# A change to a kernel

A Trainium2 kernel in raw Bass. Each change is traced through the code before it is run; then its result is given, and at the end why.

## The inputs

From the reference program:

~~~python
D_MODEL = 1024
BATCH = 1
SEQ = 2048
DEPTH = 1
DEC_BATCH = 8
DEC_SEQ = 16
PAST_LEN = 128
CHUNK = 64
D_MIX = D_MODEL
D_A = D_MIX // 2
D_B = D_MIX - D_A
N_GROUPS_A = 4
GROUP_DIM_A = D_A // N_GROUPS_A
GMLP_CHUNK = 128
N_HEADS_B = 8
HEAD_DIM_B = D_B // N_HEADS_B
LEFT_CHUNKS = 8
BAND = (LEFT_CHUNKS + 1) * CHUNK
MAX_REL = 128
N_REL = 2 * MAX_REL + 1
D_IN = 3 * D_A + 4 * D_B
ALPHA = (2 * DEPTH) ** 0.25
BETA = (8 * DEPTH) ** -0.25
LN_EPS = 1e-5
kernel_name = "hybrid_gmlp_bandattn_stream_step"
_drawn_inputs = setup_inputs
def setup_inputs(seed: int = 0) -> dict:
    key = jax.random.key(seed)
    ks = jax.random.split(key, 13)
    kv_past = min(LEFT_CHUNKS * CHUNK, PAST_LEN)
    def nrm(k, shape):
        return jax.random.normal(k, shape, jnp.float32)
    return {
        'x_prompt': nrm(ks[0], (BATCH, SEQ, D_MODEL)),
        'x_sample': nrm(ks[1], (DEC_BATCH, DEC_SEQ, D_MODEL)),
        'cache_k': nrm(ks[2], (DEPTH, DEC_BATCH, kv_past, N_HEADS_B, HEAD_DIM_B)),
        'cache_v': nrm(ks[3], (DEPTH, DEC_BATCH, kv_past, N_HEADS_B, HEAD_DIM_B)),
        'w_in': nrm(ks[4], (DEPTH, D_MODEL, D_IN)) * (D_MODEL ** -0.5),
        'w_sgu': nrm(ks[5], (DEPTH, N_GROUPS_A, GMLP_CHUNK, GMLP_CHUNK)) * (GMLP_CHUNK ** -0.5),
        'b_sgu': 1.0 + 0.1 * nrm(ks[6], (DEPTH, N_GROUPS_A, GMLP_CHUNK)),
        'ln_v_g': 1.0 + 0.1 * nrm(ks[7], (DEPTH, D_A)),
        'ln_v_b': 0.02 * nrm(ks[8], (DEPTH, D_A)),
        'rel_bias': 0.2 * nrm(ks[9], (DEPTH, N_HEADS_B, N_REL)),
        'w_out': nrm(ks[10], (DEPTH, D_MIX, D_MODEL)) * (D_MIX ** -0.5 * BETA),
        'ln_g': 1.0 + 0.1 * nrm(ks[11], (DEPTH, D_MODEL)),
        'ln_b': 0.02 * nrm(ks[12], (DEPTH, D_MODEL)),
    }
def setup_inputs(seed=0):
    import zlib
    import numpy as np
    out = dict(_drawn_inputs(seed))
    spreads = {}
    factors = {'b_sgu': 4.051, 'ln_v_b': 2.957, 'rel_bias': 8.0, 'ln_b': 2.906}
    for name, (base, spread) in spreads.items():
        noise = np.random.default_rng([zlib.crc32(name.encode()), seed]).standard_normal(out[name].shape)
        drawn = base * np.exp(spread * noise) if base else spread * noise
        out[name] = __import__('jax').numpy.asarray(drawn.astype(out[name].dtype))
    for name, factor in factors.items():
        out[name] = (out[name] * factor).astype(out[name].dtype)
    return out
~~~

## The kernel

This version passes the check below. Parts that the changes do not touch are left out, as marked.

~~~python
import numpy as np
import concourse.bass as bass
from concourse import mybir
from contextlib import ExitStack
P = 128
D = 1024
KC = D // P
SEQ = 2048
SB, SN = 8, 16
T = SEQ + SB * SN
TILES = T // P
PTILES = SEQ // P
GRP = 4
HD = 64
HEADS = 8
PAST = 128
SKEYS = PAST + SN
WIN = 640
CLIP = 128
REL = 6 * P
KEEP = 512
NEAR = 320
CHUNKS = [(0, 512), (512, 512), (1024, 384), (1408, 384), (1792, 384)]
NCH = len(CHUNKS)
PIECES = [(0, k0, k0 + 1) for k0 in range(KC)] + [(c, k0, k0 + 2) for c in range(1, NCH) for k0 in range(0, KC, 2)]
PIECES_OF = [[m for m, (c, _, _) in enumerate(PIECES) if c == n] for n in range(NCH)]
ALPHA = 2.0 ** 0.25
EPS = 1e-5
QSCALE = -(HD ** -0.5)
MASKED = 3.0e38
KR = 6
TAIL = 4
IDLE_PRODUCTS = 9
GROUPS = [("z", 0), ("z", 1)] + [("va", g) for g in range(GRP)]
# ... lines 35 to 37 left out
NGROUPS = len(GROUPS)
SINGLE = range(6, 24)
V_FIRST = 24
SLOT = [4, None, 0, 1, 2, 3, 4, 0, 1, 2, 3, 4, 0, 1, 2, 3, 4, 0, 1, 2, 0, 1, 3, 4, 0, 1, 2, 3]
LOADED_BEFORE = [SLOT[2:i].count(s) for i, s in enumerate(SLOT)]
LOADS_IN = {i: [i + 2] for i in SINGLE}
LOADS_IN.update({6: [7, 8], 22: [24, 25, 26], 23: [27]})
SPLITS_IN = {(i, 2): [i + 1] for i in SINGLE}
SPLITS_IN.update({(23, 0): [24], (23, 1): [25], (23, 2): [26], (23, 3): [27]})
V_EARLY = 12
def projections():
    events = [("chunk", i, c) for c in range(NCH) for i in range(2)]
    events += [("va", t) for t in range(TILES)]
    events += [("chunk", i, c) for i in SINGLE for c in range(NCH)]
    return events + [("v", t) for t in range(TILES)]
EVENTS = projections()
DONE = {event: n + 1 for n, event in enumerate(EVENTS)}
# ... lines 55 to 64 left out
BANK, BANK_USED = banks()
def stores():
    place, count, turn = {}, [0] * 4, 0
# ... lines 68 to 81 left out
STAGED, STORES = stores()
OPENING_STORES = [len(range(s, 2 * NCH, 4)) for s in range(4)]
STORES_BEFORE_V = [STORES[0], STORES[1], STAGED["v", 0][0][1], STAGED["v", 1][0][1]]
def counted(kinds):
    out = {}
    for event in EVENTS:
        if event[0] == "chunk" and GROUPS[event[1]][0] in kinds:
            out[event] = len(out) + 1
    return out
HANDED = counted(("z", "za", "q", "k"))
U_COUNT = counted(("u",))
ZA_COUNT = counted(("za",))
def key_tiles(t):
    return min(t, 4) + 1
UNITS = [(t, p) for t in range(PTILES) for p in range(GRP)]
NU = len(UNITS)
def turned_copies(u):
    n = key_tiles(UNITS[u][0])
    return (n > 4) + (2 if u % 2 and n >= 4 else 1)
def before(count):
    out = [0]
    for u in range(NU):
        out.append(out[-1] + count(u))
    return out
COPIES_BEFORE = before(turned_copies)
TURNED_BEFORE = before(lambda u: 4 if key_tiles(UNITS[u][0]) > 4 else 2)
V_CYCLES = TILES - V_EARLY
CYCLES = V_CYCLES + 2 * TILES
START = [V_CYCLES + 2 * n for n in range(TILES)]
STORE = [START[n] + (3 if n < TILES - TAIL else 2) for n in range(TILES)]
X_LOAD = [V_CYCLES, V_CYCLES] + [STORE[n - 2] for n in range(2, TILES)]
POOL_TILES = TILES - TAIL
SLOTS = 6
STREAM_IN = [V_CYCLES + 2 + 2 * b for b in range(SB)]
def at_cycle(cycle, later):
    return [b for b in range(SB) if STREAM_IN[b] + later == cycle]
def key_runs(t):
    if t == 2:
        return [(0, 1, 0), (0, 3, P)]
    if t < 4:
        return [(0, t + 1, 0)]
    first = (t - 4) % KR
    n = min(5, KR - first)
    n = 3 if n == 5 else n
    return [(first, n, 512 - n * P), ((first + n) % KR, 5 - n, 512)]
def score_columns(t):
    return (key_runs(t)[0][2], 512 if t == 2 else key_tiles(t) * P)
def skewed(s_skew, heads, queries, past, keys):
    first = WIN - 1 - past
    flat = s_skew.rearrange("h i m -> h (i m)")[heads, first:first + queries * REL]
    return flat.rearrange("h (i m) -> i h m", m=REL)[:, :, 0:keys]
def hybrid_stream_step(nc, x, x_t, w_all, w_o, w_sgu, b_sgu, ln_v_g, ln_v_b, rel_rev, ln_g, ln_b,
                       cache_k, cache_v, y_out, v_all, k_tail, gv_out):
    f32, f32r = mybir.dt.float32, mybir.dt.float32r
    ALU = mybir.AluOpType
    ACT = mybir.ActivationFunctionType
    ctx = ExitStack()
    with ctx:
        def dram(name, shape, dt=f32):
            return nc.dram_tensor(name, shape, dt).ap()
        def sem(name):
            return ctx.enter_context(nc.semaphore(name))
# ... lines 144 to 151 left out
        def at(name, offset, shape, dt=f32):
            return nc.alloc_sbuf_tensor_at(name, [P, *shape], dt, offset=base + offset)
        x_at = [2 * KC * 4 * t0 for t0, _ in CHUNKS]
# ... lines 155 to 161 left out
        u_at, here = here, here + 4 * T
# ... lines 163 to 176 left out
        ident = at("ident", here + 4096, [P])
# ... lines 178 to 181 left out
        slab = ctx.enter_context(nc.sbuf_tensor("slab", [P, (here + base - nc.sbuf_base) // 4], f32))
        q = [at(f"q{s}", x_at[0] + 4096 * s, [2 * GRP, P], f32r) for s in range(2)]
        k = at("k", x_at[0] + 8192, [2 * GRP, KR * P], f32r)
        bias = at("bias", x_at[1], [2 * NEAR + HEADS * NEAR])
        prob = [at(f"prob{s}", x_at[1] + 12800 + 2560 * s if s < 5 else u_at + 5120, [WIN]) for s in range(SLOTS)]
        pt = [at("pt0", x_at[1] + 27136, [10, P]), at("pt1", u_at, [10, P])]
        low, den, rden = (at(name, x_at[1] + 32256 + 64 * j, [SLOTS + 1]) for j, name in enumerate(("low", "den", "rden")))
        stats_o = at("stats_o", x_at[1] + 32448, [12])
# ... lines 190 to 208 left out
        pts, prob_s = at("pts", st_at, [2, P]), at("prob_s", st_at + 1024, [SKEYS])
        ysb = at("ysb", st_at + 4096, [GRP, P])
        vnew = at("vnew", st_at + 6144, [512])
        s_out = ctx.enter_context(nc.psum_tensor("s_out", [P, 3, 512], f32))
        s_one = ctx.enter_context(nc.psum_tensor("s_one", [P, 2, 512], f32))
        pt_both = ctx.enter_context(nc.psum_tensor("pt_ps", [P, 2, 8, HD], f32))
        o_ps = ctx.enter_context(nc.psum_tensor("o_ps", [P, 512], f32))
        s_ps = [s_out[:, 0:2].rearrange("p a b -> p (a b)"), s_one[:].rearrange("p a b -> p (a b)")]
        out_ps = s_out[:, 2]
        fifth_ps = s_out[:, 1:3, P:2 * P]
        bank = [s_ps[0][:, 0:512], s_ps[0][:, 512:1024], s_ps[1][:, 0:512], s_ps[1][:, 512:1024],
                pt_both[:, 0].rearrange("p g t -> p (g t)")]
        mix_ps = [o_ps[:], out_ps]
        const_ready = sem("const_ready")
        zeroed = sem("zeroed")
        par_loaded = sem("par_loaded")
# ... lines 225 to 269 left out
        biased = sem("biased")
# ... lines 271 to 273 left out
        turned = sem("turned")
        pt_copied = sem("pt_copied")
# ... lines 276 to 280 left out
        out_read = sem("out_read")
# ... lines 282 to 303 left out
        s_turned = sem("s_turned")
        s_copied = sem("s_copied")
# ... lines 306 to 309 left out
        def w_high(i):
            return big_w[:, 0] if SLOT[i] is None else ring[:, SLOT[i], 0]
        def w_low(i):
            return big_w[:, 1] if SLOT[i] is None else ring[:, SLOT[i], 1]
        def w_raw(i):
            return big_raw[:] if SLOT[i] is None else raw[SLOT[i]][:]
        def piece(m):
            c, k0, k1 = PIECES[m]
            return c, (slice(None), slice(k0, k1), slice(None))
        def slot(unit, h):
            return (2 * unit + h) % SLOTS
        def out_bank(half):
            return s_ps[0][:, 0:512] if V_CYCLES + half > NU // 2 and half % 2 else out_ps
        def out_free(half):
            return half - 1 if V_CYCLES + half > NU // 2 else half
        def has_fifth(unit):
            return 0 <= unit < NU and key_tiles(UNITS[unit][0]) > 4
        def closes_tile(unit):
            return 0 <= unit < NU and UNITS[unit][1] == GRP - 1
        block = ctx.enter_context(nc.Block())
        @block.sync
        def _(sp):
            for m in range(len(PIECES)):
                c, held = piece(m)
                t0, n = CHUNKS[c]
                sp.dma_start(x_raw[c][held], x_t[:, held[1], t0:t0 + n]).then_inc(x_loaded[m], 16)
            def store_chunk(i, c):
                kind, g = GROUPS[i]
# ... lines 338 to 356 left out
            def load_mixb(m):
                g, c = divmod(m, NCH)
                t0, n = CHUNKS[c]
                sp.dma_start(mixb[m % 2][:, 0:n], s_mix[g, :, t0:t0 + n]).then_inc(mixb_loaded[m % 2], 16)
# ... lines 361 to 403 left out
            def store_v(t):
                (s, _), (b, used) = STAGED["v", t][0], BANK["v", t]
                sp.wait_ge(evac[b], used + 1)
                sp.dma_start(v_all[t * P:t * P + P, :], st[s][:]).then_inc(st_stored[s], 16)
# ... lines 408 to 412 left out
            def load_v(t):
                s, before = STAGED["v", t][0]
                sp.wait_ge(st_stored[s], 16 * (before + 1))
                sp.dma_start(v[t % KR][:], v_all[t * P:t * P + P, :]).then_inc(v_loaded[t % 2], 16)
            def load_z(t):
                sp.dma_start(z[t % 2][:], s_z[:, :, t * P:t * P + P].rearrange("g c t -> c g t")).then_inc(z_loaded[t % 2], 16)
            def load_y(n):
                if n >= 2:
                    sp.wait_ge(out_done, 2 * n - 2)
                sp.dma_start(yr[n % 2][:, 0:GRP, :], s_y[:, :, n * P:n * P + P].rearrange("k c t -> c k t")).then_inc(y_loaded[n % 2], 16)
            def load_x(n):
                if n >= 2:
                    sp.wait_ge(r_stored[n % 2], 16 * (n // 2))
                sp.dma_start(r[n % 2][:], x[n * P:n * P + P, :]).then_inc(r_loaded[n % 2], 16)
            def load_wo(j):
                h, k0 = j // 4, 2 * (j % 4)
                sp.dma_start(wo_raw[h][:, k0:k0 + 2, :], w_o[h, :, k0:k0 + 2, :]).then_inc(wo_loaded[j], 16)
            def load_keys(b):
                sp.dma_start(kt[:, :, 0:PAST], cache_k[b, :, :, :]).then_inc(k_loaded, 16)
            def load_values(b):
                sp.dma_start(vc[:], cache_v[b, :, :]).then_inc(vs_loaded, 16)
                sp.dma_start(vnew[0:SN, :], v_all[SEQ + b * SN:SEQ + b * SN + SN, :]).then_inc(vs_loaded, 16)
# ... lines 435 to 450 left out
            for cycle in range(CYCLES + 2):
# ... lines 452 to 458 left out
                    load_z(1)
                if 1 <= cycle < V_CYCLES:
                    store_v(V_EARLY + cycle - 1)
                if cycle == START[0] - 3:
                    sp.wait_ge(proj_done, DONE["v", 13])
                    for j in range(4):
                        load_wo(j)
# ... lines 466 to 596 left out
        def _(act):
            def load_z_w(i, j):
                k_j = slice(2 * j, 2 * j + 2)
                act.dma_start(w_raw(i)[:, k_j, :], w_all[i, :, k_j, :]).then_inc(z_w_loaded[i][j], 16)
            def z_high(i, j):
                k_j = slice(2 * j, 2 * j + 2)
                act.wait_ge(z_w_loaded[i][j], 16)
                nc.scalar.activation(w_high(i)[:, k_j, :], w_raw(i)[:, k_j, :], ACT.Copy).then_inc(z_w_high, 1)
            def load_w(i):
                act.dma_start(w_raw(i), w_all[i, :, :, :]).then_inc(w_loaded[SLOT[i]], 16)
            def high(i):
                act.wait_ge(w_loaded[SLOT[i]], 16 * LOADED_BEFORE[i] + 16)
                nc.scalar.activation(w_high(i), w_raw(i), ACT.Copy).then_inc(wh_done, 1)
# ... lines 610 to 648 left out
            def copy_v(t):
                (s, stored), (b, _) = STAGED["v", t][0], BANK["v", t]
                act.wait_ge(proj_done, DONE["v", t])
                act.wait_ge(st_stored[s], 16 * stored)
                nc.scalar.activation(st[s][:], bank[b], ACT.Copy).then_inc(evac[b], 1)
# ... lines 654 to 696 left out
            def copy_turned(unit):
                if not 0 <= unit < NU:
                    return
                n = key_tiles(UNITS[unit][0])
                if n > 4:
                    act.wait_ge(turned, TURNED_BEFORE[unit] + 2)
                    held = pt[unit % 2][:, 8:10, :].rearrange("p g (h t) -> p h g t", h=2)
                    nc.scalar.activation(held, fifth_ps.rearrange("p h (g t) -> p h g t", g=2), ACT.Copy).then_inc(pt_copied, 1)
                act.wait_ge(turned, TURNED_BEFORE[unit + 1])
                if unit == 1:
                    act.wait_ge(ya_full, GRP * NCH)
                m = min(8, 2 * n)
                at_m = [slice(0, 4), slice(4, 8)] if unit % 2 and n >= 4 else [slice(0, m)]
                for blocks in at_m:
                    held = pt[unit % 2][:, blocks, :].rearrange("p g (h t) -> p h g t", h=2)
                    nc.scalar.activation(held, pt_both[:, :, blocks, :], ACT.Copy).then_inc(pt_copied, 1)
            def exponent(unit, h):
                if not 0 <= unit < NU:
                    return
                n = score_columns(UNITS[unit][0])[1]
                s = slot(unit, h)
                act.wait_ge(biased, 2 * unit + h + 1)
                nc.scalar.activation(prob[s][:, 0:n], prob[s][:, 0:n], ACT.Exp, bias=low[:, s:s + 1], scale=-1.0,
                                     accum_out=den[:, s:s + 1]).then_inc(expd, 1)
            def stream_exponent(b):
                act.wait_ge(s_biased, b + 1)
                nc.scalar.activation(prob_s[:], prob_s[:], ACT.Exp, bias=low[:, SLOTS:SLOTS + 1], scale=-1.0,
                                     accum_out=den[:, SLOTS:SLOTS + 1]).then_inc(s_expd, 1)
            def place_stream(b):
                at_b = slice(b * SN, b * SN + SN)
                if b == 0:
                    act.wait_ge(qd_zero, 1)
                else:
                    act.wait_ge(s_scored, b)
                nc.scalar.activation(kt[:, :, PAST:SKEYS], ks[:, :, at_b], ACT.Copy).then_inc(q_ready, 1)
                nc.scalar.activation(qd[0:HD, :, 0:SN], qs[0:HD, :, at_b], ACT.Copy).then_inc(q_ready, 1)
                nc.scalar.activation(qd[HD:P, :, SN:2 * SN], qs[HD:P, :, at_b], ACT.Copy).then_inc(q_ready, 1)
            def copy_stream(b):
                if b == 0:
                    act.wait_ge(st_stored[0], 16 * STORES[0])
                else:
                    act.wait_ge(s_weighed, b)
                act.wait_ge(s_turned, 2 * (b + 1))
                past, new = (pt_both[:, half].rearrange("p g t -> p (g t)")[:, 0:P] for half in range(2))
                nc.scalar.activation(pts[:, 0, :], past, ACT.Copy).then_inc(s_copied, 1)
                nc.scalar.activation(pts[0:SN, 1, :], new[0:SN], ACT.Copy).then_inc(s_copied, 1)
            def keep_sums(b):
                act.wait_ge(s_weighed, b + 1)
                nc.scalar.activation(so[:], o_ps[:, 0:P], ACT.Copy).then_inc(so_kept, 1)
            def y_high_part(n):
                act.wait_ge(y_loaded[n % 2], 16 * (n // 2 + 1))
                if n < PTILES:
                    act.wait_ge(gated, n + 1)
                    nc.scalar.activation(yh[n % 2][:], yr[n % 2][:], ACT.Copy).then_inc(y_high, 1)
                else:
                    act.wait_ge(ys_ready, 2 * SB)
                    nc.scalar.activation(yh[n % 2][:, GRP:KC, :], ysb[:], ACT.Copy)
                    nc.scalar.activation(yh[n % 2][:, 0:GRP, :], yr[n % 2][:, 0:GRP, :], ACT.Copy).then_inc(y_high, 1)
            def centre(n):
                act.wait_ge(shifted, n + 1)
                nc.scalar.activation(r[n % 2][:], r[n % 2][:], ACT.Identity, bias=shift[n % 2][:],
                                     scale=rstd[n % 2][:]).then_inc(centred, 1)
            for cycle in range(CYCLES):
                copy_turned(2 * cycle - 3)
                exponent(2 * cycle - 1, 0)
                copy_turned(2 * cycle - 2)
                exponent(2 * cycle - 1, 1)
                for h in range(2):
                    exponent(2 * cycle, h)
                for b in at_cycle(cycle, 0):
                    stream_exponent(b)
                if 1 <= cycle < V_CYCLES:
                    copy_v(V_EARLY + cycle - 1)
                for n in range(TILES):
                    if START[n] - 2 == cycle:
                        y_high_part(n)
                for b in at_cycle(cycle, 2):
                    keep_sums(b)
                for n in range(POOL_TILES):
                    if START[n] + 2 == cycle:
                        centre(n)
                for b in at_cycle(cycle, -1):
                    place_stream(b)
                for b in at_cycle(cycle, 1):
                    copy_stream(b)
                if cycle == V_CYCLES - 1:
                    copy_v(V_EARLY + cycle)
        @block.vector
        def _(dve):
# ... lines 786 to 790 left out
            def low_part(i):
                dve.wait_ge(wh_done, i - 1)
                nc.vector.tensor_tensor(w_low(i), w_raw(i), w_high(i).bitcast(f32),
                                        ALU.subtract).then_inc(w_ready, 1)
# ... lines 795 to 904 left out
            def add_stream_bias(b):
                if b == 0:
                    dve.wait_ge(sbias_loaded, 16 * HEADS)
                    dve.wait_ge(st_stored[0], 16 * STORES[0])
                else:
                    dve.wait_ge(s_turned, 2 * b)
                dve.wait_ge(s_scored, b + 1)
                dve.nop(nofuse=True)
                nc.vector.tensor_tensor_reduce(out=prob_s[:], in0=s_ps[0][:, 0:SKEYS], in1=sbias[:], scale=1.0,
                                               scalar=MASKED, op0=ALU.add, op1=ALU.min,
                                               accum_out=low[:, SLOTS:SLOTS + 1]).then_inc(s_biased, 1)
            def normalise(unit, h):
                if not 0 <= unit < NU:
                    return
                t, _ = UNITS[unit]
                lo, n = P if t == 2 else 0, score_columns(t)[1]
                s, count = slot(unit, h), 2 * unit + h + 1
                dve.wait_ge(expd, count)
                nc.vector.reciprocal(rden[:, s:s + 1], den[:, s:s + 1]).then_inc(rden_ready, 1)
                dve.wait_ge(rden_ready, count)
                nc.vector.tensor_scalar(prob[s][:, lo:n], prob[s][:, lo:n], rden[:, s:s + 1], None,
                                        ALU.mult).then_inc(normed, 1)
            def normalise_stream(b):
                dve.wait_ge(s_expd, b + 1)
                nc.vector.reciprocal(rden[:, SLOTS:SLOTS + 1], den[:, SLOTS:SLOTS + 1]).then_inc(s_rden_ready, 1)
                dve.wait_ge(s_rden_ready, b + 1)
                nc.vector.tensor_scalar(prob_s[:], prob_s[:], rden[:, SLOTS:SLOTS + 1], None, ALU.mult).then_inc(s_normed, 1)
            def gate(t):
                dve.wait_ge(z_loaded[t % 2], 16 * (t // 2 + 1))
                if t >= 2:
                    dve.wait_ge(out_done, 2 * t - 2)
                dve.wait_ge(weighed, GRP * (t + 1))
                nc.vector.scalar_tensor_tensor(out=yr[t % 2][:, GRP:KC, :],
                                               in0=o_ps[:].rearrange("p (g t) -> p g t", g=GRP), scalar=0.5,
                                               in1=z[t % 2][:], op0=ALU.mult, op1=ALU.mult).then_inc(gated, 1)
            def gate_stream(b):
                at_b = slice(b * SN, b * SN + SN)
                dve.wait_ge(zs_loaded, 16)
                if b == 0:
                    dve.wait_ge(st_stored[2], 16 * STORES[2])
                dve.wait_ge(so_back, b + 1)
                o = o_ps[:, P:2 * P].rearrange("p (g t) -> p g t", g=GRP)
                for h in range(2):
                    rows = slice(HD * h, HD * h + HD)
                    nc.vector.scalar_tensor_tensor(out=ysb[rows, :, at_b], in0=o[rows, :, SN * h:SN * h + SN],
                                                   scalar=0.5, in1=zs[rows, :, at_b], op0=ALU.mult,
                                                   op1=ALU.mult).then_inc(ys_ready, 1)
            def residual(n, h):
                at_h = slice(512 * h, 512 * h + 512)
                if h == 0:
                    dve.wait_ge(r_loaded[n % 2], 16 * (n // 2 + 1))
                dve.wait_ge(out_done, 2 * n + h + 1)
                nc.vector.scalar_tensor_tensor(out=r[n % 2][:, at_h], in0=r[n % 2][:, at_h], scalar=ALPHA,
                                               in1=out_bank(2 * n + h), op0=ALU.mult, op1=ALU.add).then_inc(out_read, 1)
            def statistics(n, h):
                at_h = slice(512 * h, 512 * h + 512)
                dve.wait_ge(out_read, 2 * n + h + 1)
                nc.vector.bn_stats(stats_o[:, 6 * h:6 * h + 6], r[n % 2][:, at_h]).then_inc(half_stats, 1)
# ... lines 963 to 969 left out
            def finish(n):
# ... lines 971 to 976 left out
                for part in range(2):
                    at_d = slice(D // 2 * part, D // 2 * (part + 1))
                    nc.vector.scalar_tensor_tensor(out=r[n % 2][:, at_d], in0=r[n % 2][:, at_d], scalar=rstd[n % 2][:],
                                                   in1=offset[:, at_d], op0=ALU.mult, op1=ALU.add).then_inc(last_ready, 1)
            def biases(unit):
                if unit < NU:
                    for h in range(2):
                        add_bias(unit, h)
            def y_low_part(n):
                dve.wait_ge(y_high, n + 1)
                if n < PTILES:
                    nc.vector.tensor_tensor(yl[n % 2][:], yr[n % 2][:], yh[n % 2][:].bitcast(f32),
                                            ALU.subtract).then_inc(y_split, 1)
                else:
                    nc.vector.tensor_tensor(yl[n % 2][:, GRP:KC, :], ysb[:], yh[n % 2][:, GRP:KC, :].bitcast(f32), ALU.subtract)
                    nc.vector.tensor_tensor(yl[n % 2][:, 0:GRP, :], yr[n % 2][:, 0:GRP, :],
                                            yh[n % 2][:, 0:GRP, :].bitcast(f32), ALU.subtract).then_inc(y_split, 1)
            for cycle in range(CYCLES):
                biases(2 * cycle)
                if closes_tile(2 * cycle - 3):
                    gate(UNITS[2 * cycle - 3][0])
                for b in at_cycle(cycle, 0):
                    add_stream_bias(b)
                for n in range(TILES):
                    if START[n] - 1 == cycle:
                        y_low_part(n)
                for unit in (2 * cycle - 1, 2 * cycle):
                    for h in range(2):
                        normalise(unit, h)
                for b in at_cycle(cycle, 0):
                    normalise_stream(b)
                n, h = divmod(cycle - V_CYCLES, 2)
                if n >= 0:
                    residual(n, h)
                for b in at_cycle(cycle, 2):
                    gate_stream(b)
                biases(2 * cycle + 1)
                if n >= 0:
# ... lines 1015 to 1020 left out
        def _(pe):
# ... lines 1022 to 1036 left out
            def project_tile(kind, t, k0, k1):
                b, used = BANK[kind, t]
                c = max(n for n in range(NCH) if CHUNKS[n][0] <= t * P)
                cols = slice(t * P - CHUNKS[c][0], t * P - CHUNKS[c][0] + P)
                if k0 == 0:
                    if t == 0:
                        pe.wait_ge(w_ready, (6 if kind == "va" else NGROUPS) - 2)
                    if used:
                        pe.wait_ge(evac[b], used)
                out = bank[b].rearrange("p (g t) -> p g t", g=GRP)
                for kc in range(k0, k1):
                    for a, (xx, side) in enumerate(((xh[c], 0), (xh[c], 1), (xl[c], 0))):
                        last = nc.tensor.matmul(out, xx[:, kc, cols], ring[:, 0:GRP, side, kc, :],
                                                start=kc == 0 and a == 0, stop=kc == KC - 1 and a == 2)
                if k1 == KC:
                    last.then_inc(proj_done, 1)
# ... lines 1053 to 1094 left out
            def scores(unit):
                if unit >= NU:
                    return
                t, p = UNITS[unit]
                if p == 0:
                    pe.wait_ge(qk_loaded[t % 2], 32 * (t // 2 + 1))
                if unit == 0:
                    for b in (0, 2):
                        pe.wait_ge(evac[b], BANK_USED[b])
                if (t, p) == (4, 0):
                    for b in (1, 3):
                        pe.wait_ge(evac[b], BANK_USED[b])
                if unit > 0:
                    pe.wait_ge(biased, 2 * unit)
                if has_fifth(unit - 3):
                    pe.wait_ge(pt_copied, COPIES_BEFORE[unit - 3] + 1)
                for b in at_cycle(unit // 2, 0):
                    if unit % 2:
                        pe.wait_ge(s_biased, b + 1)
                runs = key_runs(t)
                for first, count, at_c in runs:
                    for i, (a, c) in enumerate(((0, 0), (0, 1), (1, 0))):
                        for h in range(2):
                            rows = slice(HD * h, HD * h + HD)
                            last = nc.tensor.matmul(s_ps[h][:, at_c:at_c + count * P], q[t % 2][rows, a * GRP + p, :],
                                                    k[rows, c * GRP + p, first * P:(first + count) * P],
                                                    start=i == 0, stop=i == 2)
                            if i == 2 and first == runs[-1][0] and at_c == runs[-1][2]:
                                last.then_inc(scored, 1)
            def stream_scores(b, cycle):
                pe.wait_ge(k_loaded, 16 * (b + 1))
                pe.wait_ge(q_ready, 3 * (b + 1))
                pe.wait_ge(biased, min(4 * cycle + 1, 2 * NU))
                for p in range(GRP):
                    last = nc.tensor.matmul(s_ps[0][2 * SN * p:2 * SN * (p + 1), 0:SKEYS], qd[:, p, :], kt[:, p, :],
                                            start=True, stop=True)
                last.then_inc(s_scored, 1)
            def turn(unit, halves_out):
                if not 0 <= unit < NU:
                    return
                t, _ = UNITS[unit]
                nk = key_tiles(t)
                pe.wait_ge(normed, 2 * unit + 2)
                if has_fifth(unit):
                    pe.wait_ge(biased, min(2 * (unit + 2) + 1, 2 * NU))
                    pe.wait_ge(out_read, halves_out)
                    for h in range(2):
                        for half in range(2):
                            rows = slice(HD * half, HD * half + HD)
                            last = nc.tensor.transpose(fifth_ps[:, half, HD * h:HD * h + HD],
                                                       prob[slot(unit, h)][rows, 4 * P:5 * P], ident[rows, rows])
                            if h == 1:
                                last.then_inc(turned, 1)
                if unit == 0:
                    pe.wait_ge(evac[4], BANK_USED[4])
                else:
                    pe.wait_ge(pt_copied, COPIES_BEFORE[unit])
                for b in at_cycle((unit + 1) // 2, 1):
                    if unit % 2:
                        pe.wait_ge(s_copied, 2 * (b + 1))
                lo, blocks = P if t == 2 else 0, min(8, 2 * nk)
                for i in range(blocks):
                    b, h = i // 2, i % 2
                    for half in range(2):
                        rows = slice(HD * half, HD * half + HD)
                        last = nc.tensor.transpose(pt_both[:, half, i, :], prob[slot(unit, h)][rows, lo + b * P:lo + (b + 1) * P],
                                                   ident[rows, rows])
                        if i == blocks - 1:
                            last.then_inc(turned, 1)
            def turn_stream(b, cycle):
                pe.wait_ge(s_normed, b + 1)
                pe.wait_ge(pt_copied, COPIES_BEFORE[2 * cycle - 1])
                past, new = (pt_both[:, half].rearrange("p g t -> p (g t)")[:, 0:P] for half in range(2))
                nc.tensor.transpose(past, prob_s[:, 0:PAST], ident[:]).then_inc(s_turned, 1)
                nc.tensor.transpose(new[0:SN], prob_s[:, PAST:SKEYS], ident[:]).then_inc(s_turned, 1)
            def weigh(unit):
                if not 0 <= unit < NU:
                    return
                t, p = UNITS[unit]
                nk = key_tiles(t)
                if p == 0:
                    if t:
                        pe.wait_ge(gated, t)
                    else:
                        pe.wait_ge(mixed, TILES)
                    streams = len([b for b in range(SB) if STREAM_IN[b] + 2 <= 2 * t + 1])
                    if streams:
                        pe.wait_ge(ys_ready, 2 * streams)
                    pe.wait_ge(v_loaded[t % 2], 16 * (t // 2 + 1))
                pe.wait_ge(pt_copied, COPIES_BEFORE[unit] + (nk > 4) + 1)
                for b in range(nk):
                    if b == 2:
                        pe.wait_ge(pt_copied, COPIES_BEFORE[unit + 1])
                    for h in range(2):
                        last = nc.tensor.matmul(o_ps[64 * h:64 * h + 64, p * P:(p + 1) * P],
                                                v[(t + 1 - nk + b) % KR][:, p * P + 64 * h:p * P + 64 * h + 64],
                                                pt[unit % 2][:, 2 * b + h, :], start=b == 0, stop=b == nk - 1,
                                                skip_group_check=True)
                last.then_inc(weighed, 1)
            def weigh_stream(b, cycle):
                pe.wait_ge(s_copied, 2 * (b + 1))
                pe.wait_ge(gated, (cycle - 1) // 2)
                pe.wait_ge(vs_loaded, 32 * (b + 1))
                for src, vals in ((pts[:, 0, :], vc), (pts[0:SN, 1, :], vnew)):
                    n = PAST if vals is vc else SN
                    for g in range(GRP):
                        cols = slice(2 * SN * g, 2 * SN * (g + 1))
                        last = nc.tensor.matmul(o_ps[cols, 0:P], src[:, cols], vals[0:n, g * P:(g + 1) * P],
                                                start=vals is vc, stop=vals is vnew, skip_group_check=True,
                                                tile_position=(0, 2 * SN * g))
                last.then_inc(s_weighed, 1)
            def turn_back(b):
                pe.wait_ge(so_kept, b + 1)
                nc.tensor.transpose(o_ps[:, P:2 * P], so[:], ident[:]).then_inc(so_back, 1)
            def project_out(n, h, c0, c1):
                if h == 0 and c0 == 0:
                    pe.wait_ge(y_split, n + 1)
                if n == 0:
                    pe.wait_ge(wo_done, 4 * h + c1 // 2)
                half = 2 * n + h
                if c0 == 0:
                    if half:
                        pe.wait_ge(out_read, out_free(half))
                    else:
                        pe.wait_ge(mixed, TILES)
                for c in range(c0, c1):
                    for a, (y, w) in enumerate(((yh, wo_h), (yh, wo_l), (yl, wo_h))):
                        last = nc.tensor.matmul(out_bank(half), y[n % 2][:, c, :], w[h][:, c, :],
                                                start=c == 0 and a == 0, stop=c == KC - 1 and a == 2)
                if c1 == KC:
                    last.then_inc(out_done, 1)
            def middle(cycle):
                if cycle < V_CYCLES:
                    project_tile("v", V_EARLY + cycle, 0, KC if cycle == V_CYCLES - 1 else KC // 2)
                    return
                n, h = divmod(cycle - V_CYCLES, 2)
                if has_fifth(2 * cycle - 2):
                    pe.wait_ge(pt_copied, COPIES_BEFORE[2 * cycle - 2] + 1)
                project_out(n, h, 0, 4)
                for b in at_cycle(cycle, 2):
                    weigh_stream(b, cycle)
                project_out(n, h, 4, 8)
            for cycle in range(CYCLES):
                halves_out = cycle - V_CYCLES
                scores(2 * cycle)
                weigh(2 * cycle - 3)
                turn(2 * cycle - 2, halves_out)
                for b in at_cycle(cycle, 0):
                    stream_scores(b, cycle)
                middle(cycle)
                for b in at_cycle(cycle, 1):
                    turn_stream(b, cycle)
                for b in at_cycle(cycle, 2):
                    turn_back(b)
                scores(2 * cycle + 1)
                weigh(2 * cycle - 2)
                turn(2 * cycle - 1, halves_out + 1)
                if cycle < V_CYCLES - 1:
                    project_tile("v", V_EARLY + cycle, KC // 2, KC)
def lay_out(x_prompt, x_sample, cache_k, cache_v, w_in, w_sgu, b_sgu, ln_v_g, ln_v_b, rel_bias, w_out, ln_g, ln_b):
    c = np.ascontiguousarray
    w_in, w_out = np.asarray(w_in)[0], np.asarray(w_out)[0]
    x = np.concatenate([np.asarray(x_prompt).reshape(SEQ, D), np.asarray(x_sample).reshape(SB * SN, D)])
    base = {"u": 0, "va": 512, "za": 1024, "q": 1536, "k": 2048, "v": 2560, "z": 3072}
    groups = [w_in[:, base[kind] + g * P:base[kind] + g * P + P] for kind, g in GROUPS]
    w_all = np.stack([g.reshape(KC, P, P).transpose(1, 0, 2) for g in groups])
    return {
        "x": c(x),
        "x_t": c(x.T.reshape(KC, P, T).transpose(1, 0, 2)),
        "w_all": c(w_all),
        "w_o": c(w_out.reshape(KC, P, 2, 512).transpose(2, 1, 0, 3)),
        "w_sgu": c(np.asarray(w_sgu)[0].transpose(2, 0, 1)), "b_sgu": c(np.asarray(b_sgu).reshape(-1)),
        "ln_v_g": c(np.asarray(ln_v_g)[0]), "ln_v_b": c(np.asarray(ln_v_b)[0]),
        "rel_rev": c(np.asarray(rel_bias)[0][:, ::-1]),
        "ln_g": c(np.asarray(ln_g)[0]), "ln_b": c(np.asarray(ln_b)[0]),
        "cache_k": c(np.asarray(cache_k).reshape(SB, PAST, GRP, P).transpose(0, 3, 2, 1)),
        "cache_v": c(np.asarray(cache_v).reshape(SB, PAST, HEADS * HD)),
    }
def kernel(x_prompt, x_sample, cache_k, cache_v, w_in, w_sgu, b_sgu, ln_v_g, ln_v_b, rel_bias, w_out, ln_g, ln_b):
# ... lines 1274 to 1278 left out
    args = {n: nc.dram_tensor(n, a.shape, mybir.dt.from_np(a.dtype), kind="ExternalInput").ap()
            for n, a in arrays.items()}
    outs = {"y_out": (T, D), "v_all": (T, HEADS * HD), "k_tail": (GRP, P, T - SEQ + KEEP), "gv_out": (SB * SN, 512)}
    for n, shape in outs.items():
        args[n] = nc.dram_tensor(n, shape, mybir.dt.float32, kind="ExternalOutput").ap()
# ... lines 1284 to 1293 left out
~~~

## The check

Each version is built for the chip and then run in the instruction-level simulator with its race detector on. The run must end, and the outputs must be finite and agree with the reference within bounds. A version can fail by a data race, a semaphore race, a deadlock, NaN or inf, wrong values, a read of memory that it has not written, or a refusal by the build. The simulator fills memory that was never written with NaN and refuses most reads of bytes that still belong to an earlier tile. The race detector takes semaphore waits and drains, with what follows from them, as order. Queue order serves between TensorE's matmuls and transposes, except in the row-tile case below; on another engine it does not order a compute instruction's write after an earlier compute instruction's read, whatever the distance. It also counts as data races, when nothing orders them, two engines on one PSUM bank and 32-partition quadrant, reads included; two matmuls from different row tiles of one tiling mode into one bank and quadrant; and two Pool instructions in which different Q7 cores both read or both write the same 16 partitions, the cores being counted from each operand's start partition. A wait on an engine's compute instruction covers its earlier compute instructions. Most reads of SBUF or PSUM bytes last written under another tensor's name are refused, padding included.

## Change 1, to the kernel above

~~~diff
--- before.py
+++ after.py
@@ -44,7 +44,7 @@
 LOADS_IN.update({6: [7, 8], 22: [24, 25, 26], 23: [27]})
 SPLITS_IN = {(i, 2): [i + 1] for i in SINGLE}
 SPLITS_IN.update({(23, 0): [24], (23, 1): [25], (23, 2): [26], (23, 3): [27]})
-V_EARLY = 12
+V_EARLY = 13
 def projections():
     events = [("chunk", i, c) for c in range(NCH) for i in range(2)]
     events += [("va", t) for t in range(TILES)]
@@ -96,8 +96,7 @@
 UNITS = [(t, p) for t in range(PTILES) for p in range(GRP)]
 NU = len(UNITS)
 def turned_copies(u):
-    n = key_tiles(UNITS[u][0])
-    return (n > 4) + (2 if u % 2 and n >= 4 else 1)
+    return 3 if key_tiles(UNITS[u][0]) > 4 else 1
 def before(count):
     out = [0]
     for u in range(NU):
@@ -111,8 +110,8 @@
 STORE = [START[n] + (3 if n < TILES - TAIL else 2) for n in range(TILES)]
 X_LOAD = [V_CYCLES, V_CYCLES] + [STORE[n - 2] for n in range(2, TILES)]
 POOL_TILES = TILES - TAIL
-SLOTS = 6
-STREAM_IN = [V_CYCLES + 2 + 2 * b for b in range(SB)]
+SLOTS = 4
+STREAM_IN = [V_CYCLES + 3 + 2 * b for b in range(SB)]
 def at_cycle(cycle, later):
     return [b for b in range(SB) if STREAM_IN[b] + later == cycle]
 def key_runs(t):
@@ -183,7 +182,7 @@
         q = [at(f"q{s}", x_at[0] + 4096 * s, [2 * GRP, P], f32r) for s in range(2)]
         k = at("k", x_at[0] + 8192, [2 * GRP, KR * P], f32r)
         bias = at("bias", x_at[1], [2 * NEAR + HEADS * NEAR])
-        prob = [at(f"prob{s}", x_at[1] + 12800 + 2560 * s if s < 5 else u_at + 5120, [WIN]) for s in range(SLOTS)]
+        prob = [at(f"prob{s}", x_at[1] + 12800 + 2560 * s, [WIN]) for s in range(SLOTS)]
         pt = [at("pt0", x_at[1] + 27136, [10, P]), at("pt1", u_at, [10, P])]
         low, den, rden = (at(name, x_at[1] + 32256 + 64 * j, [SLOTS + 1]) for j, name in enumerate(("low", "den", "rden")))
         stats_o = at("stats_o", x_at[1] + 32448, [12])
@@ -209,16 +208,14 @@
         pts, prob_s = at("pts", st_at, [2, P]), at("prob_s", st_at + 1024, [SKEYS])
         ysb = at("ysb", st_at + 4096, [GRP, P])
         vnew = at("vnew", st_at + 6144, [512])
-        s_out = ctx.enter_context(nc.psum_tensor("s_out", [P, 3, 512], f32))
-        s_one = ctx.enter_context(nc.psum_tensor("s_one", [P, 2, 512], f32))
+        s_ps = [ctx.enter_context(nc.psum_tensor(f"s_ps{h}", [P, 1024], f32)) for h in range(2)]
         pt_both = ctx.enter_context(nc.psum_tensor("pt_ps", [P, 2, 8, HD], f32))
         o_ps = ctx.enter_context(nc.psum_tensor("o_ps", [P, 512], f32))
-        s_ps = [s_out[:, 0:2].rearrange("p a b -> p (a b)"), s_one[:].rearrange("p a b -> p (a b)")]
-        out_ps = s_out[:, 2]
-        fifth_ps = s_out[:, 1:3, P:2 * P]
+        out_ps = ctx.enter_context(nc.psum_tensor("out_ps", [P, 512], f32))
+        fifth_ps = [s_ps[half][:, 640:768] for half in range(2)]
         bank = [s_ps[0][:, 0:512], s_ps[0][:, 512:1024], s_ps[1][:, 0:512], s_ps[1][:, 512:1024],
                 pt_both[:, 0].rearrange("p g t -> p (g t)")]
-        mix_ps = [o_ps[:], out_ps]
+        mix_ps = [o_ps, out_ps]
         const_ready = sem("const_ready")
         zeroed = sem("zeroed")
         par_loaded = sem("par_loaded")
@@ -319,7 +316,7 @@
         def slot(unit, h):
             return (2 * unit + h) % SLOTS
         def out_bank(half):
-            return s_ps[0][:, 0:512] if V_CYCLES + half > NU // 2 and half % 2 else out_ps
+            return s_ps[0][:, 0:512] if V_CYCLES + half > NU // 2 and half % 2 else out_ps[:]
         def out_free(half):
             return half - 1 if V_CYCLES + half > NU // 2 else half
         def has_fifth(unit):
@@ -459,7 +456,7 @@
                     load_z(1)
                 if 1 <= cycle < V_CYCLES:
                     store_v(V_EARLY + cycle - 1)
-                if cycle == START[0] - 3:
+                if cycle == 1:
                     sp.wait_ge(proj_done, DONE["v", 13])
                     for j in range(4):
                         load_wo(j)
@@ -700,16 +697,15 @@
                 n = key_tiles(UNITS[unit][0])
                 if n > 4:
                     act.wait_ge(turned, TURNED_BEFORE[unit] + 2)
-                    held = pt[unit % 2][:, 8:10, :].rearrange("p g (h t) -> p h g t", h=2)
-                    nc.scalar.activation(held, fifth_ps.rearrange("p h (g t) -> p h g t", g=2), ACT.Copy).then_inc(pt_copied, 1)
+                    for half in range(2):
+                        held = pt[unit % 2][:, 8:10, HD * half:HD * half + HD]
+                        nc.scalar.activation(held, fifth_ps[half].rearrange("p (g t) -> p g t", g=2), ACT.Copy).then_inc(pt_copied, 1)
                 act.wait_ge(turned, TURNED_BEFORE[unit + 1])
                 if unit == 1:
                     act.wait_ge(ya_full, GRP * NCH)
                 m = min(8, 2 * n)
-                at_m = [slice(0, 4), slice(4, 8)] if unit % 2 and n >= 4 else [slice(0, m)]
-                for blocks in at_m:
-                    held = pt[unit % 2][:, blocks, :].rearrange("p g (h t) -> p h g t", h=2)
-                    nc.scalar.activation(held, pt_both[:, :, blocks, :], ACT.Copy).then_inc(pt_copied, 1)
+                held = pt[unit % 2][:, 0:m, :].rearrange("p g (h t) -> p h g t", h=2)
+                nc.scalar.activation(held, pt_both[:, :, 0:m, :], ACT.Copy).then_inc(pt_copied, 1)
             def exponent(unit, h):
                 if not 0 <= unit < NU:
                     return
@@ -737,9 +733,8 @@
                 else:
                     act.wait_ge(s_weighed, b)
                 act.wait_ge(s_turned, 2 * (b + 1))
-                past, new = (pt_both[:, half].rearrange("p g t -> p (g t)")[:, 0:P] for half in range(2))
-                nc.scalar.activation(pts[:, 0, :], past, ACT.Copy).then_inc(s_copied, 1)
-                nc.scalar.activation(pts[0:SN, 1, :], new[0:SN], ACT.Copy).then_inc(s_copied, 1)
+                nc.scalar.activation(pts[:, 0, :], s_ps[0][:, 0:P], ACT.Copy).then_inc(s_copied, 1)
+                nc.scalar.activation(pts[0:SN, 1, :], s_ps[1][0:SN, 0:P], ACT.Copy).then_inc(s_copied, 1)
             def keep_sums(b):
                 act.wait_ge(s_weighed, b + 1)
                 nc.scalar.activation(so[:], o_ps[:, 0:P], ACT.Copy).then_inc(so_kept, 1)
@@ -757,28 +752,28 @@
                 nc.scalar.activation(r[n % 2][:], r[n % 2][:], ACT.Identity, bias=shift[n % 2][:],
                                      scale=rstd[n % 2][:]).then_inc(centred, 1)
             for cycle in range(CYCLES):
-                copy_turned(2 * cycle - 3)
-                exponent(2 * cycle - 1, 0)
                 copy_turned(2 * cycle - 2)
-                exponent(2 * cycle - 1, 1)
                 for h in range(2):
                     exponent(2 * cycle, h)
-                for b in at_cycle(cycle, 0):
-                    stream_exponent(b)
                 if 1 <= cycle < V_CYCLES:
                     copy_v(V_EARLY + cycle - 1)
                 for n in range(TILES):
-                    if START[n] - 2 == cycle:
+                    if START[n] - 1 == cycle:
                         y_high_part(n)
-                for b in at_cycle(cycle, 2):
-                    keep_sums(b)
                 for n in range(POOL_TILES):
                     if START[n] + 2 == cycle:
                         centre(n)
                 for b in at_cycle(cycle, -1):
                     place_stream(b)
+                for b in at_cycle(cycle, 2):
+                    keep_sums(b)
                 for b in at_cycle(cycle, 1):
                     copy_stream(b)
+                copy_turned(2 * cycle - 1)
+                for b in at_cycle(cycle, 0):
+                    stream_exponent(b)
+                for h in range(2):
+                    exponent(2 * cycle + 1, h)
                 if cycle == V_CYCLES - 1:
                     copy_v(V_EARLY + cycle)
         @block.vector
@@ -992,22 +987,23 @@
                     nc.vector.tensor_tensor(yl[n % 2][:, 0:GRP, :], yr[n % 2][:, 0:GRP, :],
                                             yh[n % 2][:, 0:GRP, :].bitcast(f32), ALU.subtract).then_inc(y_split, 1)
             for cycle in range(CYCLES):
-                biases(2 * cycle)
                 if closes_tile(2 * cycle - 3):
                     gate(UNITS[2 * cycle - 3][0])
-                for b in at_cycle(cycle, 0):
-                    add_stream_bias(b)
+                biases(2 * cycle)
+                for h in range(2):
+                    normalise(2 * cycle - 1, h)
+                for b in at_cycle(cycle, 1):
+                    normalise_stream(b)
+                for h in range(2):
+                    normalise(2 * cycle, h)
                 for n in range(TILES):
                     if START[n] - 1 == cycle:
                         y_low_part(n)
-                for unit in (2 * cycle - 1, 2 * cycle):
-                    for h in range(2):
-                        normalise(unit, h)
-                for b in at_cycle(cycle, 0):
-                    normalise_stream(b)
                 n, h = divmod(cycle - V_CYCLES, 2)
                 if n >= 0:
                     residual(n, h)
+                for b in at_cycle(cycle, 0):
+                    add_stream_bias(b)
                 for b in at_cycle(cycle, 2):
                     gate_stream(b)
                 biases(2 * cycle + 1)
@@ -1106,13 +1102,15 @@
                         pe.wait_ge(evac[b], BANK_USED[b])
                 if unit > 0:
                     pe.wait_ge(biased, 2 * unit)
-                if has_fifth(unit - 3):
-                    pe.wait_ge(pt_copied, COPIES_BEFORE[unit - 3] + 1)
-                for b in at_cycle(unit // 2, 0):
-                    if unit % 2:
+                if unit % 2:
+                    for b in at_cycle(unit // 2, 0):
                         pe.wait_ge(s_biased, b + 1)
+                    for b in at_cycle(unit // 2, 1):
+                        pe.wait_ge(s_copied, 2 * (b + 1))
                 runs = key_runs(t)
                 for first, count, at_c in runs:
+                    if at_c == 512 and has_fifth(unit - 2):
+                        pe.wait_ge(pt_copied, COPIES_BEFORE[unit - 2] + 2)
                     for i, (a, c) in enumerate(((0, 0), (0, 1), (1, 0))):
                         for h in range(2):
                             rows = slice(HD * h, HD * h + HD)
@@ -1124,24 +1122,23 @@
             def stream_scores(b, cycle):
                 pe.wait_ge(k_loaded, 16 * (b + 1))
                 pe.wait_ge(q_ready, 3 * (b + 1))
-                pe.wait_ge(biased, min(4 * cycle + 1, 2 * NU))
+                pe.wait_ge(biased, 4 * cycle + 2)
                 for p in range(GRP):
                     last = nc.tensor.matmul(s_ps[0][2 * SN * p:2 * SN * (p + 1), 0:SKEYS], qd[:, p, :], kt[:, p, :],
                                             start=True, stop=True)
                 last.then_inc(s_scored, 1)
-            def turn(unit, halves_out):
+            def turn(unit):
                 if not 0 <= unit < NU:
                     return
                 t, _ = UNITS[unit]
                 nk = key_tiles(t)
                 pe.wait_ge(normed, 2 * unit + 2)
                 if has_fifth(unit):
-                    pe.wait_ge(biased, min(2 * (unit + 2) + 1, 2 * NU))
-                    pe.wait_ge(out_read, halves_out)
+                    pe.wait_ge(biased, min(2 * (unit + 2), 2 * NU))
                     for h in range(2):
                         for half in range(2):
                             rows = slice(HD * half, HD * half + HD)
-                            last = nc.tensor.transpose(fifth_ps[:, half, HD * h:HD * h + HD],
+                            last = nc.tensor.transpose(fifth_ps[half][:, HD * h:HD * h + HD],
                                                        prob[slot(unit, h)][rows, 4 * P:5 * P], ident[rows, rows])
                             if h == 1:
                                 last.then_inc(turned, 1)
@@ -1149,9 +1146,6 @@
                     pe.wait_ge(evac[4], BANK_USED[4])
                 else:
                     pe.wait_ge(pt_copied, COPIES_BEFORE[unit])
-                for b in at_cycle((unit + 1) // 2, 1):
-                    if unit % 2:
-                        pe.wait_ge(s_copied, 2 * (b + 1))
                 lo, blocks = P if t == 2 else 0, min(8, 2 * nk)
                 for i in range(blocks):
                     b, h = i // 2, i % 2
@@ -1163,10 +1157,9 @@
                             last.then_inc(turned, 1)
             def turn_stream(b, cycle):
                 pe.wait_ge(s_normed, b + 1)
-                pe.wait_ge(pt_copied, COPIES_BEFORE[2 * cycle - 1])
-                past, new = (pt_both[:, half].rearrange("p g t -> p (g t)")[:, 0:P] for half in range(2))
-                nc.tensor.transpose(past, prob_s[:, 0:PAST], ident[:]).then_inc(s_turned, 1)
-                nc.tensor.transpose(new[0:SN], prob_s[:, PAST:SKEYS], ident[:]).then_inc(s_turned, 1)
+                pe.wait_ge(biased, 4 * cycle + 2)
+                nc.tensor.transpose(s_ps[0][:, 0:P], prob_s[:, 0:PAST], ident[:]).then_inc(s_turned, 1)
+                nc.tensor.transpose(s_ps[1][0:SN, 0:P], prob_s[:, PAST:SKEYS], ident[:]).then_inc(s_turned, 1)
             def weigh(unit):
                 if not 0 <= unit < NU:
                     return
@@ -1181,10 +1174,8 @@
                     if streams:
                         pe.wait_ge(ys_ready, 2 * streams)
                     pe.wait_ge(v_loaded[t % 2], 16 * (t // 2 + 1))
-                pe.wait_ge(pt_copied, COPIES_BEFORE[unit] + (nk > 4) + 1)
+                pe.wait_ge(pt_copied, COPIES_BEFORE[unit + 1])
                 for b in range(nk):
-                    if b == 2:
-                        pe.wait_ge(pt_copied, COPIES_BEFORE[unit + 1])
                     for h in range(2):
                         last = nc.tensor.matmul(o_ps[64 * h:64 * h + 64, p * P:(p + 1) * P],
                                                 v[(t + 1 - nk + b) % KR][:, p * P + 64 * h:p * P + 64 * h + 64],
@@ -1228,27 +1219,24 @@
                     project_tile("v", V_EARLY + cycle, 0, KC if cycle == V_CYCLES - 1 else KC // 2)
                     return
                 n, h = divmod(cycle - V_CYCLES, 2)
-                if has_fifth(2 * cycle - 2):
-                    pe.wait_ge(pt_copied, COPIES_BEFORE[2 * cycle - 2] + 1)
                 project_out(n, h, 0, 4)
+                project_out(n, h, 4, 8)
+            for cycle in range(CYCLES):
+                turn(2 * cycle - 2)
+                scores(2 * cycle)
+                middle(cycle)
+                for b in at_cycle(cycle, 0):
+                    stream_scores(b, cycle)
                 for b in at_cycle(cycle, 2):
                     weigh_stream(b, cycle)
-                project_out(n, h, 4, 8)
-            for cycle in range(CYCLES):
-                halves_out = cycle - V_CYCLES
-                scores(2 * cycle)
-                weigh(2 * cycle - 3)
-                turn(2 * cycle - 2, halves_out)
-                for b in at_cycle(cycle, 0):
-                    stream_scores(b, cycle)
-                middle(cycle)
                 for b in at_cycle(cycle, 1):
                     turn_stream(b, cycle)
+                turn(2 * cycle - 1)
                 for b in at_cycle(cycle, 2):
                     turn_back(b)
                 scores(2 * cycle + 1)
                 weigh(2 * cycle - 2)
-                turn(2 * cycle - 1, halves_out + 1)
+                weigh(2 * cycle - 1)
                 if cycle < V_CYCLES - 1:
                     project_tile("v", V_EARLY + cycle, KC // 2, KC)
 def lay_out(x_prompt, x_sample, cache_k, cache_v, w_in, w_sgu, b_sgu, ln_v_g, ln_v_b, rel_bias, w_out, ln_g, ln_b):
~~~

### Trace

1. The hunks, in order:
- `V_EARLY = 13`: `V_CYCLES` 5→4, `CYCLES` 39→38, `START[n]` = 4+2n.
- `turned_copies`: 3 or 1 (`pt_copied` counts).
- `SLOTS = 4`, `STREAM_IN` = 7+2b.
- `prob`: four slots, all in the x_at[1] region.
- PSUM: `s_ps0`, `s_ps1` (2 banks each), own `out_ps`, `fifth_ps` at columns 640:768 of each `s_ps`; `mix_ps` holds tensors.
- `out_bank` returns `out_ps[:]`.
- SP: weight loading at `cycle == 1`.
- ACT `copy_turned`: two fifth copies, one main copy.
- ACT `copy_stream` reads `s_ps`; loop reordered, `y_high_part` at START-1.
- DVE loop reordered; `normalise_stream` one cycle later.
- PE `scores`, `stream_scores`, `turn`, `turn_stream`, `weigh`: new waits; loop reordered.

2. Constants. START[0]-3 was 2 and is now 1; v tile 13 is projected in cycle 0 (13+0), so `DONE["v", 13]` is reachable at SP cycle 1. Tile 13 ends column 1791, the end of chunk 3, as before. Late v tiles are 13, 14, 15, 16 in cycles 0..3; `copy_v` runs 13, 14, 15 in cycles 1..3 and 16 at the end of cycle 3. Streams stay at absolute cycles 7, 9, ..., 21 (5+2 before, 4+3 now). `banks` and `stores` are partly left out; their results feed the waits by name.

3. PSUM space: 2+2+2 (`pt_ps`, 4 KiB) +1+1 = 8 banks, as many as exist. Every printed `s_ps[h][:, ...]` and `bank` slice stays inside 1024 columns, and a bank starts at 512. `mix_ps` is now a pair of tensors; the `mix` and `mix_bias` users are left out, so how they index it is not visible. A tensor is indexable as an AP, so an ordinary slice works.

4. Counts. For five-key tiles `copy_turned` increments twice for the fifth and once for the rest: 3. Otherwise once. `turned`: two increments at h==1 plus two at the last block: 4 or 2, matching `TURNED_BEFORE`. `weigh` waits `COPIES_BEFORE[unit + 1]`, all of its unit's copies.

5. Can four prob slots be overwritten early? Unit u shares slots with u-2. `add_bias` is left out, but it must follow `scored` to have data. The PE order is `turn(2c-2)`, `scores(2c)` and `turn(2c-1)`, `scores(2c+1)`. So the score completion of unit u covers the transposes of u-2, which read `prob`. The Trainium skill's TensorE page says that matmuls complete in program order. `low` and `den` of u-2 are consumed before `normed`, hence before that turn. No overwrite.

6. Is the fifth block's bank free when `turn` writes it? For turn(2c-2), `biased` must be 4c: units to 2c-1, the last ones scored. For turn(2c-1), 4c+2: unit 2c, scored just before. Turn(63) needs min(130,128)=128. The waits match the new positions and are met: biases(2c-1) runs in DVE cycle c-1, biases(2c) early in cycle c.

7. Is the fifth read before scores overwrite it? `key_runs` for t>=4 always ends its first run at column 512 and begins its second there; only the second touches bank 1. `if at_c == 512 and has_fifth(unit - 2)` waits `COPIES_BEFORE[unit-2] + 2`: both fifth copies. Unit 16 has unit 14 (t=3), no fifth. Unit 18 waits on 16. ACT reads bank 1 while PE writes bank 0, so no collision. DVE reads only after `scored`, past that wait.

8. Row tiles. Fifth half 0 (rows 0:64) goes to `s_ps[0]`, half 1 to `s_ps[1]`; scores use rows h into `s_ps[h]`. Different row tiles therefore stay in different banks, and `pt_both` halves are a bank each.

9. `pt` buffers: weigh(2c-2), weigh(2c-1) end cycle c, before turn(2c) and turn(2c+1). `copy_turned(u)` waits for turn(u), which covers weigh(u-2). `pt_both`: turn waits `COPIES_BEFORE[unit]`, so the preceding unit's copies are complete.

10. Streams, b=0. Cycle 7: `stream_scores` waits `biased` 30 (units 0..14), then writes bank 0 of `s_ps[0]`; scores(15) waits `s_biased` 1. Cycle 8: `normalise_stream`, then `turn_stream` waits `s_normed` 1 and `biased` 34 (through unit 16), writing bank 0 of both; scores(17) waits `s_copied` 2. No path goes from the transposes to another `s_ps` bank-0 write before that wait: turn(15) between them writes `pt_both`, and later odd turns add bank 1. The removed `pt_copied` and `s_copied` waits in turn guarded `pt_both`, which streams no longer use. The largest unclamped value is 4*22+2=90, below 128.

11. Cycle 9: `weigh_stream(0)` waits `gated` 4; gate(3) opens DVE cycle 9 (2*9-3=15). `keep_sums`, `turn_back`, `gate_stream` follow, and weigh(16), t=4, waits `ys_ready` 2 because 7+2 <= 9. Thus `o_ps` is not overwritten. `prob_s`: add_stream_bias(1) in cycle 9 waits `s_turned` 2, set in cycle 8. `pts`: copy_stream(1) in cycle 10 waits `s_weighed` 1, set in cycle 9.

12. Does any cycle of waits close? In odd cycle c, ACT does copy_turned(2c-2), exponent(2c), y_high, keep_sums, copy_turned(2c-1), stream_exponent, exponent(2c+1). turn(2c-1) needs normalise(2c-1), whose exponent ended ACT cycle c-1. turn_back needs keep_sums, which precedes copy_turned(2c-1) on ACT. DVE's normalise(2c) needs exponent(2c), early; residual needs middle(c), ahead of stream_scores on PE; biases(2c+1) needs scores(2c+1), after turn_back. In even c, copy_stream needs turn_stream, ahead of turn(2c-1). None closes. `centre` waits `shifted`, whose producer lines are left out; nothing printed shows it waiting on later ACT work.

13. y_high_part(n) at 2n+3: gate(n) opens that same DVE cycle and y_low_part follows, so project_out at START[n]=2n+4 gets `y_split`. For n=16 the cycle is 35, after `ys_ready` 16 (cycle 23). Old `yh` readers: gate waits `out_done` 2t-2, tile t-2 complete. For n=16, `load_y` waits `out_done` 30.

14. Tail. Half 29 (cycle 33) takes `s_ps[0][:, 0:512]` with `out_read` 28. That residual precedes biases(63) on DVE, so is unit 63's bias read covered? PE passed turn(63) in cycle 32, which waits `normed` 128, after that bias. Half 30 waits 29 and half 31 waits 30, each the last user of its bank. The removed middle wait on `pt_copied` guarded the fifth in `out_ps`, now elsewhere.

15. copy_turned(1) moves to cycle 1 and keeps `ya_full`; its producers are not printed, but the mixing that PE runs precedes its cycle loop. `prob` lost only the slot at u_at+5120; slots end at 12800+10240=23040, below `pt0` at 27136.

16. Weighing: the schedule is moved consistently and each dropped wait has lost its hazard. The riskiest new access is the fifth transposed into bank 1 of both score tensors, closed by `biased, min(2 * (unit + 2), 2 * NU)` before and `COPIES_BEFORE[unit - 2] + 2` after. Remaining doubt lies in left-out users of `mix_ps`, `SLOTS` and `shifted`. The forecast is that it passes.

Verdict before the run: it passes the check (chance of passing: 86 in 100).

### Result

The version failed with a data race.

~~~text
PsumBankConflict: PSUM bank conflict (core 0): PE WRITE(s_ps0) and the earlier Activation READ(s_ps0) both use PSUM bank 1, partitions 0-31, and nothing orders them: the earlier instruction is Activation instruction #609 and engine PE is only synchronized with Activation instructions through #608.
Prior Instruction I-2417 : ACT Activation wait:S[turned]>=218 out=[dt.float32@pt0_104_set+1024:[[1280, 128], [128, 2], [1, 64]]] in=[dt.float32@s_ps0_set+640:[[1024, 128], [1, 128]], 0, 1, 0] func=ActivationFunctionType.Copy  update:S[pt_copied]++1
Current Instruction I-11609 :  PE Matmult wait:S[biased]>=128 out=[dt.float32@s_ps0_set+640:[[1024, 128], [1, 64]]] in=[dt.float32@ident_89_set:[[128, 64], [1, 64]], dt.float32@prob2_102_set+512:[[640, 64], [1, 128]]] start_tensor_calc=True stop_tensor_calc=True is_transpose=True tile_size=(64, 128) tile_position=(0, 0) 
~~~

## Why change 1 failed

Another version passed the same check. Against the failing version:

~~~diff
--- before.py
+++ after.py
@@ -1135,6 +1135,8 @@
                 pe.wait_ge(normed, 2 * unit + 2)
                 if has_fifth(unit):
                     pe.wait_ge(biased, min(2 * (unit + 2), 2 * NU))
+                    if has_fifth(unit - 1):
+                        pe.wait_ge(pt_copied, COPIES_BEFORE[unit - 1] + 2)
                     for h in range(2):
                         for half in range(2):
                             rows = slice(HD * half, HD * half + HD)
~~~

The pair is units 62 and 63. The copy's `turned` wait of 218 is 216 + 2, and `TURNED_BEFORE[62]` = 16·2 + 46·4 = 216. The writer reads prob2: `slot(63, 0)` = 126 % 4 = 2. So ACT may still be reading unit 62's fifth block in `s_ps0` columns 640:768 while `turn(63)` transposes into the same columns.

Mid-run, `scores(2c)` stands between `turn(2c-2)` and `turn(2c-1)` and waits `COPIES_BEFORE[unit - 2] + 2`. In cycle 32 that is `scores(64)`, which returns at `if unit >= NU`. `turn(63)` then waits `normed` 128 and `biased` 128 only; its `COPIES_BEFORE[unit]` wait follows the fifth transposes. The exponent of unit 63 precedes `copy_turned(62)` on ACT, so `normed` does not cover the copy (#609 against #608).

The before-version's `middle` waited `COPIES_BEFORE[2 * cycle - 2] + 1`, one copy covering both halves. Change 1 removed it.

The repair's `pt_copied` wait in `turn` asks for 154 + 2 = 156 for unit 63, both copies, and cures it.

The deciding rule, in the message and on the Trainium skill's PSUM page, bars two engines from one bank and quadrant unordered. A chip, not run, could raise `PSUM_COLLISION` or lose the fifth block; the 24 products of `project_out` in between may hide it.

The trace in hindsight. Step 14 met the deciding line and dismissed it: "The removed middle wait on `pt_copied` guarded the fifth in `out_ps`, now elsewhere." Moving the buffer did not end that wait's other duty, holding `turn(63)` until unit 62's fifth was copied.

Step 6 asked whether the bank is free but tested only `biased`, which speaks for DVE's reading of scores and not for ACT's reading of the previous unit's fifth.

Step 7 closed the copy with the wait in `scores` and named units 16 and 18 but never the last: `scores(64)` issues nothing, so its wait does not exist.

Step 9's `COPIES_BEFORE[unit]` wait holds for `pt_both`, which is all it claimed; it is printed after the fifth transposes and cannot guard them. Step 16 then cited the `scores` wait as the closing line for the very access that failed.

Step 15 also miscounted, with no bearing on the failure: `prob` lost two slots, the one at `u_at + 5120` and slot 4 at `x_at[1] + 12800 + 2560 * 4`, since `SLOTS` went from 6 to 4.

Running cycle 32 by hand, `turn(62)`, `scores(64)`, `middle(32)`, `turn(63)`, would have shown the gap.

To carry over. When a change removes a wait and relies on one inside a later pipeline step to keep consecutive writers of a shared PSUM region apart, run the drain cycles where that step returns early and confirm that another wait still covers the last reader.
